# A change to a kernel

A Trainium2 kernel in Tile for eight cores. Each change is traced through the code before it is run; then its result is given, and at the end why.

## The reference

~~~python
import jax, jax.numpy as jnp
from jax import lax
import numpy as np
D_MODEL = 2048
BATCH = 1
SEQ = 512
DEPTH = 1
CHUNK = 64
Q_BLOCK = 128
HEAD_DIM = 128
N_HEADS = 4
BRANCH_W = N_HEADS * HEAD_DIM
N_BRANCH = 3
LEFT_CHUNKS = 8
BAND = (LEFT_CHUNKS + 1) * CHUNK
MAX_REL = 128
N_REL = 2 * MAX_REL + 1
QKVG_COLS = N_BRANCH * 4 * BRANCH_W
IN_COLS = QKVG_COLS + N_HEADS + N_BRANCH * D_MODEL
EPS = 1e-6
NEG = -1e30
kernel_name = "hybrid_fox_chunkrel_stickbreak_gated"
def rmsnorm(x, g):
    xf = x.astype(jnp.float32)
    y = xf * lax.rsqrt(jnp.mean(xf * xf, axis=-1, keepdims=True) + EPS)
    return (y * g.astype(jnp.float32)).astype(x.dtype)
def to_heads(t):
    b, s, _ = t.shape
    return t.reshape(b, s, N_HEADS, HEAD_DIM).transpose(0, 2, 1, 3)
def from_heads(o):
    b, h, s, d = o.shape
    return o.transpose(0, 2, 1, 3).reshape(b, s, h * d)
def to_blocks(t, size):
    b, h, s, d = t.shape
    return t.reshape(b, h, s // size, size, d).transpose(2, 0, 1, 3, 4)
def from_blocks(o):
    nb, b, h, size, d = o.shape
    return o.transpose(1, 2, 0, 3, 4).reshape(b, h, nb * size, d)
def forgetting_attention(q, k, v, f_logit):
    b, h, s, d = q.shape
    nb = s // Q_BLOCK
    scale = d ** -0.5
    log_f = jax.nn.log_sigmoid(f_logit.astype(jnp.float32))
    c = jnp.cumsum(log_f, axis=1).transpose(0, 2, 1)
    outs = []
    for i in range(nb):
        lo, hi = i * Q_BLOCK, (i + 1) * Q_BLOCK
        logits = jnp.einsum('bhqd,bhkd->bhqk', q[:, :, lo:hi], k[:, :, :hi]).astype(jnp.float32) * scale
        logits = logits + c[:, :, lo:hi, None] - c[:, :, None, :hi]
        mask = jnp.arange(hi)[None, :] <= jnp.arange(lo, hi)[:, None]
        logits = jnp.where(mask, logits, NEG)
        p = jax.nn.softmax(logits, axis=-1).astype(v.dtype)
        outs.append(jnp.einsum('bhqk,bhkd->bhqd', p, v[:, :, :hi]))
    return jnp.concatenate(outs, axis=2)
def chunked_relpos_attention(q, k, v, rel_bias):
    b, h, s, d = q.shape
    nc = s // CHUNK
    scale = d ** -0.5
    pad = LEFT_CHUNKS * CHUNK
    kp = jnp.pad(k, ((0, 0), (0, 0), (pad, 0), (0, 0)))
    vp = jnp.pad(v, ((0, 0), (0, 0), (pad, 0), (0, 0)))
    qi_pos = jnp.arange(CHUNK)
    band_pos = jnp.arange(BAND)
    rel = pad + qi_pos[:, None] - band_pos[None, :]
    idx = jnp.clip(rel, -MAX_REL, MAX_REL) + MAX_REL
    bias = rel_bias[:, idx].astype(jnp.float32)
    def chunk(args):
        qc, ci = args
        start = ci * CHUNK
        kb = lax.dynamic_slice_in_dim(kp, start, BAND, axis=2)
        vb = lax.dynamic_slice_in_dim(vp, start, BAND, axis=2)
        logits = jnp.einsum('bhqd,bhkd->bhqk', qc, kb).astype(jnp.float32) * scale + bias
        valid = (start - pad + band_pos) >= 0
        logits = jnp.where(valid, logits, NEG)
        p = jax.nn.softmax(logits, axis=-1).astype(v.dtype)
        return jnp.einsum('bhqk,bhkd->bhqd', p, vb)
    o = lax.map(chunk, (to_blocks(q, CHUNK), jnp.arange(nc)))
    return from_blocks(o)
def stick_breaking_attention(q, k, v):
    b, h, s, d = q.shape
    nb = s // Q_BLOCK
    scale = d ** -0.5
    ar = jnp.arange(Q_BLOCK)
    upper = (ar[:, None] >= ar[None, :]).astype(jnp.float32)
    hp = lax.Precision.HIGHEST
    outs = []
    for i in range(nb):
        nk = i + 1
        lo, hi = i * Q_BLOCK, nk * Q_BLOCK
        z = jnp.einsum('bhqd,bhkd->bhqk', q[:, :, lo:hi], k[:, :, :hi]).astype(jnp.float32) * scale
        mask = jnp.arange(hi)[None, :] < jnp.arange(lo, hi)[:, None]
        lk = jnp.where(mask, jax.nn.log_sigmoid(-z), 0.0).reshape(b, h, Q_BLOCK, nk, Q_BLOCK)
        r_in = jnp.einsum('bhqnk,kj->bhqnj', lk, upper, precision=hp)
        tot = r_in[..., 0]
        nbk = jnp.arange(nk)
        later_m = (nbk[:, None] > nbk[None, :]).astype(jnp.float32)
        later = jnp.einsum('bhqm,mn->bhqn', tot, later_m, precision=hp)
        r = (r_in + later[..., None]).reshape(b, h, Q_BLOCK, hi)
        a = jnp.where(mask, jnp.exp(z + r), 0.0).astype(v.dtype)
        outs.append(jnp.einsum('bhqk,bhkd->bhqd', a, v[:, :, :hi]))
    return jnp.concatenate(outs, axis=2)
def hybrid_layer(x, norm_g, w_in, b_f, b_gate, qk_norm_g, rel_bias, w_up, w_out):
    b, s, _ = x.shape
    hn = rmsnorm(x, norm_g)
    proj = jnp.einsum('bsd,dc->bsc', hn, w_in)
    br = proj[..., :QKVG_COLS].reshape(b, s, N_BRANCH, 4, BRANCH_W)
    f_logit = proj[..., QKVG_COLS:QKVG_COLS + N_HEADS] + b_f
    gates = jax.nn.sigmoid(proj[..., QKVG_COLS + N_HEADS:] + b_gate).reshape(b, s, N_BRANCH, D_MODEL)
    qa = rmsnorm(to_heads(br[:, :, 0, 0]), qk_norm_g[0])
    ka = rmsnorm(to_heads(br[:, :, 0, 1]), qk_norm_g[1])
    ya = forgetting_attention(qa, ka, to_heads(br[:, :, 0, 2]), f_logit)
    qb = rmsnorm(to_heads(br[:, :, 1, 0]), qk_norm_g[2])
    kb = rmsnorm(to_heads(br[:, :, 1, 1]), qk_norm_g[3])
    yb = chunked_relpos_attention(qb, kb, to_heads(br[:, :, 1, 2]), rel_bias)
    yc = stick_breaking_attention(to_heads(br[:, :, 2, 0]), to_heads(br[:, :, 2, 1]),
                                  to_heads(br[:, :, 2, 2]))
    ys = jnp.stack([from_heads(ya), from_heads(yb), from_heads(yc)], axis=2)
    ys = ys * jax.nn.silu(br[:, :, :, 3])
    up = jnp.einsum('bsnw,nwd->bsnd', ys, w_up)
    merged = jnp.sum(gates * up, axis=2)
    return x + jnp.einsum('bsd,de->bse', merged, w_out)
def setup_float32(seed: int = 0) -> dict:
    key = jax.random.key(0)
    ks = jax.random.split(key, 10)
    f32 = jnp.float32
    x = jax.random.normal(ks[0], (BATCH, SEQ, D_MODEL), f32)
    norm_g = 1.0 + 0.02 * jax.random.normal(ks[1], (DEPTH, D_MODEL), f32)
    w_in = jax.random.normal(ks[2], (DEPTH, D_MODEL, IN_COLS), f32) * D_MODEL ** -0.5
    b_f = 3.0 + 0.1 * jax.random.normal(ks[3], (DEPTH, N_HEADS), f32)
    b_gate = 0.02 * jax.random.normal(ks[4], (DEPTH, N_BRANCH * D_MODEL), f32)
    qk_norm_g = 1.0 + 0.02 * jax.random.normal(ks[5], (DEPTH, 4, HEAD_DIM), f32)
    rel_bias = 0.5 * jax.random.normal(ks[6], (DEPTH, N_HEADS, N_REL), f32)
    w_up = jax.random.normal(ks[7], (DEPTH, N_BRANCH, BRANCH_W, D_MODEL), f32) * BRANCH_W ** -0.5
    w_out = jax.random.normal(ks[8], (DEPTH, D_MODEL, D_MODEL), f32) * D_MODEL ** -0.5
    return {"x": x, "norm_g": norm_g, "w_in": w_in, "b_f": b_f, "b_gate": b_gate,
            "qk_norm_g": qk_norm_g, "rel_bias": rel_bias, "w_up": w_up, "w_out": w_out}
def reference_float32(x, norm_g, w_in, b_f, b_gate, qk_norm_g, rel_bias, w_up, w_out):
    for layer in range(DEPTH):
        x = hybrid_layer(x, norm_g[layer], w_in[layer], b_f[layer], b_gate[layer],
                         qk_norm_g[layer], rel_bias[layer], w_up[layer], w_out[layer])
    return x
_drawn_inputs = setup_float32
def setup_float32(seed=0):
    import zlib
    import numpy as np
    out = dict(_drawn_inputs(seed))
    spreads = {}
    factors = {'norm_g': 7.098, 'b_f': 22.229, 'b_gate': 8.0, 'qk_norm_g': 8.0, 'rel_bias': 3.167}
    for name, (base, spread) in spreads.items():
        noise = np.random.default_rng([zlib.crc32(name.encode()), seed]).standard_normal(out[name].shape)
        drawn = base * np.exp(spread * noise) if base else spread * noise
        out[name] = __import__('jax').numpy.asarray(drawn.astype(out[name].dtype))
    for name, factor in factors.items():
        out[name] = (out[name] * factor).astype(out[name].dtype)
    return out
def setup_inputs():
    return {k: jnp.asarray(v).astype(jnp.bfloat16) for k, v in setup_float32(0).items()}
def reference(**inputs):
    out = reference_float32(**{k: v.astype(jnp.float32) for k, v in inputs.items()})
    return jax.tree.map(lambda v: v.astype(jnp.bfloat16), out)
~~~

## The kernel

This version passes the check below.

~~~python
import numpy as np
import concourse.bass as bass
from concourse import mybir
from concourse.libnrt import (
    PhysicalAddress,
    get_dma_mask_from_physical,
    logical_to_physical_core_id,
)
from concourse.kernels.custom_comms.operand import DstId, remote_transfer
F32 = mybir.dt.float32
BF = mybir.dt.bfloat16
HF = mybir.dt.float16
ACT = mybir.ActivationFunctionType
OP = mybir.AluOpType
NEG = -1e30
G8 = [list(range(8))]
EPS = 1e-6
SCALE = 128.0 ** -0.5
def input_shard_spec():
    q = ("core_b", "hbm")
    return {
        "x": (None, "core_a", None),
        "b_f": (None, q),
        "rel_bias": (None, q, None),
        "w_up": (None, None, None, q),
        "w_out": (None, None, q),
    }
def _phys(arm, rank):
    base = arm.logical - arm.logical % 8
    return logical_to_physical_core_id(base + rank, arm.node_id_4, trn_type="TRN2")
def _engines(mask, taken, n):
    free = [e for e in range(16) if (mask & ~taken) >> e & 1][:n]
    assert len(free) == n, (hex(mask), hex(taken), n)
    return sum(1 << e for e in free)
def send(tc, name, dst_of, targets_of, src, per, n_in, dst_all, expected=3000):
    with tc.collective(replica_groups=G8, shared_outs=[dst_all], sems=1, stream=name) as cc:
        (recv,) = cc.sems
        for arm in tc.SwitchCoreId([mybir.EngineType.Pool], n=256):
            me = arm.logical % 8
            transfers, taken = [], 0
            for t in targets_of(me):
                pd = _phys(arm, t)
                m = _engines(get_dma_mask_from_physical(arm.pa.phys, pd), taken, per)
                taken |= m
                pa = PhysicalAddress.from_phys(pd)
                transfers.append(
                    remote_transfer(
                        dst_ids=[DstId(rid=pa.rid, pnc=pa.pnc)],
                        dma_engine_mask=m,
                        remote_sem=recv.sem,
                        src=src,
                        dst=dst_of(me, t),
                    )
                )
            cc.remote_dma_fused(transfers)
            if n_in(me):
                cc.wait_inc(recv, n_in(me), acquire=[dst_all], expected_ns=expected)
def kernel(tc, ins, outs):
    nc = tc.nc
    x, w_in = ins["x"], ins["w_in"]
    out = outs[0]
    table = np.zeros((2, 1), np.float32)
    table[0, 0] = NEG
    etab = nc.inline_tensor(table)
    text = nc.dram_tensor("text_ext", [1, 512], BF)
    with (
        tc.sbuf_pool(name="c", bufs=1) as cp,
        tc.sbuf_pool(name="s", bufs=2) as sp,
        tc.sbuf_pool(name="w", bufs=3) as wp,
        tc.psum_pool(name="mm", bufs=3) as pm,
        tc.psum_pool(name="lg", bufs=2) as plg,
        tc.psum_pool(name="tr", bufs=2) as ptr,
        tc.psum_pool(name="sm", bufs=1) as psm,
    ):
        pid = nc.sync.partition_id()
        hp = nc.sync.snap(pid % 4)
        he = nc.sync.snap(pid // 4)
        rel = [hp] + [nc.sync.snap((hp + i) % 4) for i in (1, 2, 3)]
        nc.scalar.preload_act_table_set("natural_log_exp_and_others")
        bulk = []
        def load(depth, **kw):
            d = nc.sync.dma_start(**kw)
            if len(bulk) >= depth:
                tc.add_manual_dep(
                    d.ins, bulk[-depth].ins.name,
                    mybir.DependencyInfo(mybir.DependencyClass.Sync, mybir.DependencyReason.DATA),
                    reason="bound the bytes queued on the DMA engines",
                )
            bulk.append(d)
        xt = cp.tile([128, 2, 2048], BF, name="xt", tag="xt")
        for tb in range(2):
            nc.sync.dma_start(out=xt[:, tb, :], in_=x[0, tb * 128:(tb + 1) * 128, :])
        rows = cp.tile([32, 128], BF, name="rows")
        nc.scalar.dma_start(out=rows[0:16, :], in_=ins["norm_g"][0].rearrange("(k p) -> k p", p=128))
        nc.scalar.dma_start(out=rows[16:20, :], in_=ins["qk_norm_g"][0])
        bg = ins["b_gate"][0].rearrange("(n q t p) -> q n t p", n=3, q=4, p=128)
        for n in range(3):
            nc.sync.dma_start(
                out=rows[20 + 4 * n:24 + 4 * n, :],
                in_=bg[bass.ds(hp, 1), n].rearrange("q t p -> (q t) p"),
            )
        em = cp.tile([128, 1], F32, name="em")
        nc.sync.dma_start(out=em[:], in_=etab[bass.ds(he, 1), :].broadcast_to([128, 1]))
        wv = w_in[0].rearrange("(k p) c -> p k c", p=128)
        wq = {}
        order = (2, 0, 1)
        wg = cp.tile([128, 3, 16, 512], BF, name="wg")
        wf = cp.tile([128, 16, 1], BF, name="wf")
        def load_gate(n):
            for k in range(0, 16, 4):
                load(3, out=wg[:, n, k:k + 4, :],
                     in_=wv[:, k:k + 4, bass.ds(hp * 512 + (6148 + n * 2048), 512)])
        for n in order:
            wq[n] = wp.tile([128, 16, 4, 128], BF, name=f"wq{n}", tag="w")
            src = wv[:, :, n * 2048:(n + 1) * 2048].rearrange("p k (c j) -> p k c j", c=4)
            step = 4 if n == 2 else 8
            for k in range(0, 16, step):
                for c in range(4):
                    load(5 if n == 2 else 3, out=wq[n][:, k:k + step, c, :],
                         in_=src[:, k:k + step, c, bass.ds(hp * 128, 128)])
            if n == 2:
                load_gate(2)
                nc.sync.dma_start(out=wf[:], in_=wv[:, :, bass.ds(hp + 6144, 1)], allow_slow_non_contiguous=True)
        load_gate(0)
        load_gate(1)
        bfb = cp.tile([128, 1], BF, name="bfb")
        nc.gpsimd.dma_start(out=bfb[:], in_=ins["b_f"][:, :].broadcast_to([128, 1]))
        tcb = cp.tile([128, 1], BF, name="tcb")
        rb = ins["rel_bias"]
        nc.gpsimd.dma_start(out=tcb[:], in_=rb[0, :, 256:257].broadcast_to([128, 1]))
        trow = cp.tile([1, 512], BF, name="trow")
        nc.gpsimd.memset(trow[:], 0.0)
        nc.gpsimd.dma_start(out=trow[:, 0:257], in_=rb[0, :, :])
        nc.gpsimd.tensor_scalar(trow[:, 257:512], trow[:, 257:512], trow[:, 256:257], None, OP.add)
        nc.gpsimd.dma_start(out=text[:, :], in_=trow[:])
        hank = cp.tile([128, 256], BF, name="hank")
        nc.gpsimd.dma_start(out=hank[:], in_=bass.AP(text, 1, [[1, 128], [1, 256]]))
        def eye(dt, name, anti=False):
            t = cp.tile([128, 128], dt, name=name)
            nc.gpsimd.memset(t[:], 0.0)
            nc.gpsimd.affine_select(
                out=t[:], in_=t[:], compare_op=OP.not_equal, fill=1.0,
                base=-127 if anti else 0, pattern=[[1 if anti else -1, 128]], channel_multiplier=1,
            )
            return t
        epsb = cp.tile([128, 1], F32, name="epsb")
        nc.vector.memset(epsb[:], EPS)
        idh, idb, ida = eye(HF, "idh"), eye(BF, "idb"), eye(BF, "ida", True)
        tri = cp.tile([128, 256], F32, name="tri")
        nc.gpsimd.memset(tri[:], 1.0)
        nc.gpsimd.affine_select(out=tri[:, 0:128], in_=tri[:, 0:128], compare_op=OP.is_ge, fill=0.0,
                                base=0, pattern=[[1, 128]], channel_multiplier=-1)
        ntri = cp.tile([128, 256], F32, name="ntri")
        nc.gpsimd.memset(ntri[:], -1.0)
        nc.gpsimd.affine_select(out=ntri[:, 128:256], in_=ntri[:, 128:256], compare_op=OP.is_gt, fill=0.0,
                                base=0, pattern=[[-1, 128]], channel_multiplier=1)
        dA = cp.tile([128, 128], F32, name="dA")
        nc.gpsimd.memset(dA[:], 0.0)
        nc.gpsimd.affine_select(out=dA[:], in_=dA[:], compare_op=OP.is_ge, fill=NEG,
                                base=0, pattern=[[-1, 128]], channel_multiplier=1)
        zero = cp.tile([128, 512], F32, name="zero")
        nc.gpsimd.memset(zero[:], 0.0)
        one = cp.tile([128, 128], F32, name="one")
        nc.gpsimd.memset(one[:], 1.0)
        bC = [cp.tile([128, 512], BF, name=f"bC{q}") for q in range(2)]
        for q in range(2):
            nc.gpsimd.tensor_scalar(bC[q][:, 0:256], zero[:, 0:256], em[:], None, OP.add)
            o = 256 + 128 * q
            if q:
                nc.gpsimd.memset(bC[q][:, 256:384], 0.0)
            nc.gpsimd.affine_select(out=bC[q][:, o:o + 128], in_=zero[:, 0:128], compare_op=OP.is_gt, fill=NEG,
                                    base=0, pattern=[[-1, 128]], channel_multiplier=1)
        ss = cp.tile([128, 2, 2], F32, name="ss")
        rr = cp.tile([128, 2], F32, name="rr")
        xn = cp.tile([128, 2, 2048], HF, name="xn", tag="xn")
        for tb in range(2):
            r = rr[:, tb:tb + 1]
            nc.scalar.activation(xn[:, tb, 0:1024], xt[:, tb, 0:1024], ACT.Square, accum_out=ss[:, tb, 0:1])
            nc.vector.tensor_tensor_reduce(xn[:, tb, 1024:2048], xt[:, tb, 1024:2048], xt[:, tb, 1024:2048], 1.0, 0.0,
                                           OP.mult, OP.add, ss[:, tb, 1:2])
            nc.vector.tensor_tensor(r, ss[:, tb, 0:1], ss[:, tb, 1:2], OP.add)
            nc.scalar.activation(r, r, ACT.Ln, bias=epsb[:], scale=1.0 / 2048)
            nc.scalar.activation(r, r, ACT.Exp, scale=-0.5)
            nc.vector.tensor_scalar(xn[:, tb, :], xt[:, tb, :], r, None, OP.mult)
        cols = cp.tile([128, 32], F32, name="cols")
        pt = ptr.tile([128, 32], BF, name="tr")
        nc.tensor.transpose(pt[:], rows[:], idb[0:32, 0:32])
        nc.vector.tensor_copy(cols[:], pt[:])
        qsc = cp.tile([128, 4], F32, name="qsc")
        nc.vector.tensor_copy(qsc[:], cols[:, 16:20])
        for j in (0, 2):
            nc.vector.tensor_scalar(qsc[:, j:j + 1], cols[:, 16 + j:17 + j], SCALE, None, OP.mult)
        hb = cp.tile([128, 12], F32, name="hb")
        nc.vector.tensor_scalar(hb[:], cols[:, 20:32], 0.5, None, OP.mult)
        hn = cp.tile([128, 16, 256], HF, name="hn")
        for k0 in (0, 8):
            for tb in range(2):
                pt = ptr.tile([128, 8, 128], HF, name="tr")
                for j in range(8):
                    nc.tensor.transpose(pt[:, j, :], xn[:, tb, (k0 + j) * 128:(k0 + j + 1) * 128], idh[:])
                dst = hn[:, k0:k0 + 8, tb * 128:(tb + 1) * 128]
                if k0 == 0 or tb == 0:
                    nc.vector.tensor_tensor(dst, pt[:], cols[:, k0:k0 + 8].unsqueeze(2).broadcast_to([128, 8, 128]), OP.mult)
                else:
                    for j in range(8):
                        nc.scalar.activation(dst[:, j, :], pt[:, j, :], ACT.Copy, scale=cols[:, k0 + j:k0 + j + 1])
        bB = [cp.tile([128, 512], BF, name=f"bB{q}") for q in range(2)]
        pt = ptr.tile([128, 2, 128], BF, name="tr")
        for j in range(2):
            nc.tensor.transpose(pt[:, j, :], hank[:, j * 128:(j + 1) * 128], ida[:])
        toep = cp.tile([128, 2, 128], F32, name="toep")
        nc.vector.tensor_copy(toep[:], pt[:])
        tcf = cp.tile([128, 1], F32, name="tcf")
        nc.gpsimd.tensor_tensor(tcf[:], tcb[:], em[:], OP.add)
        nc.gpsimd.tensor_scalar(bB[0][:, 0:128], zero[:, 0:128], tcf[:], None, OP.add)
        nc.gpsimd.tensor_scalar(bB[0][:, 128:256], toep[:, 1, :], em[:], None, OP.add)
        nc.gpsimd.tensor_scalar(bB[1][:, 0:256], zero[:, 0:256], tcf[:], None, OP.add)
        nc.gpsimd.tensor_copy(bB[1][:, 256:384], toep[:, 1, :])
        for q in range(2):
            o = 256 + 128 * q
            nc.gpsimd.tensor_copy(bB[q][:, o:o + 128], toep[:, 0, :])
            nc.gpsimd.memset(bB[q][0:64, o + 64:o + 128], NEG)
        qT = cp.tile([128, 3, 256], HF, name="qT")
        kvo = [cp.tile([128, 516], HF, name=f"kvo{n}") for n in range(3)]
        kvx = [cp.tile([128, 516], HF, name=f"kvx{n}") for n in range(3)]
        def kT(t):
            return t[:, 0:256]
        def vv(t):
            return t[:, 256:512].bitcast(BF).rearrange("p (b d) -> p b d", b=2)
        def spv(t):
            return t[:, 512:516].bitcast(F32)
        th = cp.tile([128, 3, 2, 4, 128], HF, name="th")
        def gates(n):
            for dt in range(4):
                ps = pm.tile([128, 512], F32, name="mm")
                for k in range(16):
                    nc.tensor.matmul(ps[:, 0:256], wg[:, n, k, dt * 128:(dt + 1) * 128], hn[:, k, :],
                                     start=(k == 0), stop=(k == 15))
                j = n * 4 + dt
                nc.scalar.activation(th[:, n, :, dt, :], ps[:, 0:256].rearrange("p (b s) -> p b s", b=2),
                                     ACT.Tanh, bias=hb[:, j:j + 1], scale=0.5)
        gr = cp.tile([128, 3, 2, 128], F32, name="gr")
        qk = cp.tile([128, 3, 2, 256], HF, name="qk")
        s8 = cp.tile([128, 3, 2, 2], F32, name="s8")
        jq = sp.tile([128, 128], BF, name="jq")
        for n in order:
            pss = []
            for tb in range(2):
                ps = pm.tile([128, 512], F32, name="mm")
                pss.append(ps)
            for k in range(16):
                for tb in range(2):
                    nc.tensor.matmul(pss[tb][:], hn[:, k, tb * 128:(tb + 1) * 128],
                                     wq[n][:, k].rearrange("p c j -> p (c j)"), start=(k == 0), stop=(k == 15))
            for tb in range(2):
                ps = pss[tb]
                if n == 2:
                    nc.vector.tensor_scalar(qk[:, n, tb, 0:128], ps[:, 0:128], SCALE, None, OP.mult)
                    nc.vector.tensor_copy(qk[:, n, tb, 128:256], ps[:, 128:256])
                else:
                    for c in range(2):
                        nc.scalar.activation(jq[:], ps[:, c * 128:(c + 1) * 128], ACT.Square,
                                             accum_out=s8[:, n, tb, c:c + 1])
                    sl = s8[:, n, tb, :]
                    nc.scalar.activation(sl, sl, ACT.Ln, bias=epsb[:], scale=1.0 / 128)
                    nc.scalar.activation(sl, sl, ACT.Exp, scale=-0.5)
                    for c in range(2):
                        nc.vector.tensor_scalar(qk[:, n, tb, c * 128:(c + 1) * 128], ps[:, c * 128:(c + 1) * 128],
                                                s8[:, n, tb, c:c + 1], None, OP.mult)
                nc.vector.tensor_copy(vv(kvo[n])[:, tb, :], ps[:, 256:384])
                nc.scalar.copy(gr[:, n, tb, :], ps[:, 384:512])
            pt = ptr.tile([128, 2, 2, 128], HF, name="tr")
            for c in range(2):
                for tb in range(2):
                    nc.tensor.transpose(pt[:, c, tb, :], qk[:, n, tb, c * 128:(c + 1) * 128], idh[:])
            if n == 2:
                nc.vector.tensor_copy(qT[:, n, :], pt[:, 0].rearrange("p b s -> p (b s)"))
                nc.vector.tensor_copy(kT(kvo[n]), pt[:, 1].rearrange("p b s -> p (b s)"))
            else:
                nc.vector.tensor_scalar(qT[:, n, :], pt[:, 0].rearrange("p b s -> p (b s)"), qsc[:, 2 * n:2 * n + 1], None, OP.mult)
                nc.vector.tensor_scalar(kT(kvo[n]), pt[:, 1].rearrange("p b s -> p (b s)"), qsc[:, 2 * n + 1:2 * n + 2], None, OP.mult)
            if n == 0:
                bff = cp.tile([128, 1], F32, name="bff")
                nc.vector.tensor_copy(bff[:], bfb[:])
                pf = psm.tile([128, 2], F32, name="sm")
                for tb in range(2):
                    for k in range(16):
                        nc.tensor.matmul(pf[:, tb:tb + 1], hn[:, k, tb * 128:(tb + 1) * 128], wf[:, k, :],
                                         start=(k == 0), stop=(k == 15))
                ff = sp.tile([128, 2], F32, name="ff")
                fa = sp.tile([128, 2], F32, name="fa")
                nc.vector.tensor_scalar(ff[:], pf[:], bff[:], None, OP.add)
                nc.scalar.activation(fa[:], ff[:], ACT.Abs)
                nc.scalar.activation(fa[:], fa[:], ACT.Exp, scale=-1.0)
                nc.scalar.activation(fa[:], fa[:], ACT.Ln, bias=1.0)
                nc.vector.tensor_scalar(ff[:], ff[:], -1.0, 0.0, OP.mult, OP.max)
                nc.vector.tensor_tensor(spv(kvo[0]), ff[:], fa[:], OP.add)
            w = 516 if n == 0 else 512
            send(tc, f"kv{n}", lambda me, t, n=n, w=w: kvx[n][:, 0:w], lambda me: [me ^ 4], kvo[n][:, 0:w], 8,
                 lambda me: 8, kvx[n][:, 0:w])
            if n == 2:
                gates(2)
        wu = wp.tile([128, 4, 3, 512], BF, name="wu", tag="w")
        wuv = ins["w_up"][0].rearrange("n (h p) c -> p h n c", p=128)
        for i in range(4):
            load(3, out=wu[:, i], in_=wuv[:, bass.ds(rel[i], 1)].rearrange("p h n c -> p (h n) c"))
        wo = wp.tile([128, 4, 4, 512], BF, name="wo", tag="w")
        wov = ins["w_out"][0].rearrange("(r t p) c -> p r t c", p=128, r=4)
        for i in range(4):
            load(3, out=wo[:, i], in_=wov[:, bass.ds(rel[i], 1)].rearrange("p r t c -> p (r t) c"))
        rcv = []
        for tb in range(2):
            rcv.append(cp.tile([128, 8, 512], BF, name=f"rcv{tb}", tag=("xt", "xn")[tb]))
            nc.gpsimd.memset(rcv[tb][:].rearrange("p r c -> p (r c)").bitcast(F32), 0.0)
        xr = cp.tile([128, 2, 512], BF, name="xr")
        nc.sync.dma_start(
            out=xr[:], in_=x[0].rearrange("(t p) c -> p t c", p=128)[:, :, bass.ds(hp * 512, 512)]
        )
        pc = plg.tile([128, 512], F32, name="lg")
        spb = cp.tile([128, 4, 128], F32, name="spb")
        for j in range(2):
            nc.vector.tensor_scalar(spb[:, j, :], one[:], spv(kvo[0])[:, j:j + 1], None, OP.mult)
            nc.vector.tensor_scalar(spb[:, 2 + j, :], one[:], spv(kvx[0])[:, j:j + 1], None, OP.mult)
        nc.tensor.matmul(pc[:, 256:512], spb[:, 0, :], tri[:], start=True, stop=False, skip_group_check=True)
        nc.tensor.matmul(pc[:, 384:512], spb[:, 1, :], tri[:, 0:128], start=False, stop=True, skip_group_check=True)
        nc.tensor.matmul(pc[:, 0:256], spb[:, 3, :], ntri[:], start=False, stop=False, skip_group_check=True)
        nc.tensor.matmul(pc[:, 0:128], spb[:, 2, :], ntri[:, 128:256], start=False, stop=True, skip_group_check=True)
        bA = [cp.tile([128, 512], F32, name=f"bA{q}") for q in range(2)]
        nc.vector.tensor_scalar(bA[0][:, 0:256], pc[:, 0:256], em[:], None, OP.add)
        nc.vector.tensor_tensor(bA[0][:, 256:384], pc[:, 256:384], dA[:], OP.add)
        nc.vector.tensor_copy(bA[1][:, 0:256], bA[0][:, 0:256])
        nc.vector.tensor_copy(bA[1][:, 256:384], pc[:, 256:384])
        nc.vector.tensor_tensor(bA[1][:, 384:512], pc[:, 384:512], dA[:], OP.add)
        ysT = cp.tile([128, 4, 3, 256], BF, name="ysT")
        yq = cp.tile([128, 3, 2, 128], BF, name="yq")
        for n in order:
            for q in range(2):
                nk = 384 + 128 * q
                lg = plg.tile([128, 512], F32, name="lg")
                lq = qT[:, n, q * 128:(q + 1) * 128]
                nc.tensor.matmul(lg[:, 0:256], lq, kT(kvx[n]), start=True, stop=True, skip_group_check=True)
                nc.tensor.matmul(lg[:, 256:nk], lq, kT(kvo[n])[:, 0:nk - 256], start=True, stop=True, skip_group_check=True)
                P = sp.tile([128, 512], HF, name="P")
                z = sp.tile([128, 512], F32, name="z")
                sc = sp.tile([128, 1], F32, name="sc")
                if n == 2:
                    a = sp.tile([128, 512], F32, name="a")
                    R = sp.tile([128, 512], F32, name="R")
                    nc.vector.tensor_tensor(z[:, 0:nk], lg[:, 0:nk], bC[q][:, 0:nk], OP.add)
                    nc.scalar.activation(a[:, 0:nk], z[:, 0:nk], ACT.Abs)
                    nc.scalar.activation(a[:, 0:nk], a[:, 0:nk], ACT.Exp, scale=-1.0)
                    nc.scalar.activation(a[:, 0:nk], a[:, 0:nk], ACT.Ln, bias=1.0)
                    nc.vector.scalar_tensor_tensor(a[:, 0:nk], z[:, 0:nk], 0.0, a[:, 0:nk], OP.max, OP.add)
                    nc.vector.tensor_tensor_scan(R[:, 0:nk][:, ::-1], a[:, 0:nk][:, ::-1], zero[:, 0:nk], 0.0, OP.add, OP.add)
                    nc.vector.tensor_tensor(z[:, 0:nk], z[:, 0:nk], R[:, 0:nk], OP.subtract)
                    nc.scalar.activation(P[:, 0:nk], z[:, 0:nk], ACT.Exp)
                else:
                    b = bA if n == 0 else bB
                    mx = sp.tile([128, 1], F32, name="mx")
                    sm = sp.tile([128, 1], F32, name="smt")
                    nc.vector.tensor_tensor_reduce(z[:, 0:nk], lg[:, 0:nk], b[q][:, 0:nk], 1.0, -3e38, OP.add, OP.max, mx[:])
                    nc.vector.tensor_scalar(mx[:], mx[:], -1.0, None, OP.mult)
                    nc.scalar.activation(P[:, 0:nk], z[:, 0:nk], ACT.Exp, bias=mx[:], accum_out=sm[:])
                    nc.vector.reciprocal(sc[:], sm[:])
                nb = nk // 128
                pt = ptr.tile([128, 4, 128], HF, name="tr")
                for j in range(nb):
                    nc.tensor.transpose(pt[:, j, :], P[:, j * 128:(j + 1) * 128], idh[:])
                PT = sp.tile([128, 4, 128], HF, name="PT")
                nc.vector.tensor_copy(PT[:, 0:nb, :], pt[:, 0:nb, :])
                po = psm.tile([128, 128], F32, name="sm")
                for j in range(nb):
                    v = vv(kvx[n])[:, j, :] if j < 2 else vv(kvo[n])[:, j - 2, :]
                    nc.tensor.matmul(po[:], PT[:, j, :], v, start=(j == 0), stop=(j == nb - 1))
                tg = sp.tile([128, 128], F32, name="tg")
                g = gr[:, n, q, :]
                nc.scalar.activation(tg[:], g, ACT.Tanh, scale=0.5)
                nc.vector.scalar_tensor_tensor(tg[:], tg[:], 1.0, g, OP.add, OP.mult)
                if n == 2:
                    nc.vector.tensor_tensor(yq[:, n, q, :], po[:], tg[:], OP.mult)
                else:
                    nc.vector.scalar_tensor_tensor(yq[:, n, q, :], po[:], sc[:], tg[:], OP.mult, OP.mult)
            pt = ptr.tile([128, 2, 128], BF, name="tr")
            for q in range(2):
                nc.tensor.transpose(pt[:, q, :], yq[:, n, q, :], idb[:])
            nc.vector.tensor_copy(ysT[:, 0, n, :], pt[:].rearrange("p b s -> p (b s)"))
        def group(me):
            return [me // 4 * 4 + (me + i) % 4 for i in (1, 2, 3)]
        send(tc, "ys", lambda me, t: ysT[:, (me - t) % 4], group, ysT[:, 0], 5, lambda me: 15, ysT[:, 1:4])
        gates(0)
        gates(1)
        mT = cp.tile([128, 2, 4, 4, 128], BF, name="mT")
        for tb in range(2):
            for dh in range(2):
                acc = sp.tile([128, 3, 2, 128], F32, name="acc")
                for n in range(3):
                    ps = pm.tile([128, 512], F32, name="mm")
                    pv = ps[:, 0:256].rearrange("p (b s) -> p b s", b=2)
                    for d in range(2):
                        dt = 2 * dh + d
                        for i in range(4):
                            nc.tensor.matmul(pv[:, d, :], wu[:, i, n, dt * 128:(dt + 1) * 128],
                                             ysT[:, i, n, tb * 128:(tb + 1) * 128], start=(i == 0), stop=(i == 3),
                                             skip_group_check=True)
                    nc.vector.scalar_tensor_tensor(acc[:, n], th[:, n, tb, 2 * dh:2 * dh + 2, :], 1.0, pv, OP.add, OP.mult)
                nc.vector.tensor_tensor(acc[:, 0], acc[:, 0], acc[:, 1], OP.add)
                nc.vector.tensor_tensor(mT[:, tb, 0, 2 * dh:2 * dh + 2, :], acc[:, 0], acc[:, 2], OP.add)
            send(tc, f"mg{tb}", lambda me, t, tb=tb: mT[:, tb, (me - t) % 4], group, mT[:, tb, 0], 5,
                 lambda me: 15, mT[:, tb, 1:4])
        ob = cp.tile([128, 2, 512], BF, name="ob")
        for tb in range(2):
            ps = pm.tile([128, 512], F32, name="mm")
            for i in range(4):
                for dt in range(4):
                    nc.tensor.matmul(ps[:], mT[:, tb, i, dt, :], wo[:, i, dt, :],
                                     start=(i == 0 and dt == 0), stop=(i == 3 and dt == 3))
            nc.vector.scalar_tensor_tensor(ob[:, tb, :], ps[:], 0.25, xr[:, tb, :], OP.mult, OP.add)
            send(tc, f"out{tb}", lambda me, t, tb=tb: rcv[tb][:, me], lambda me: [0], ob[:, tb, :], 8,
                 lambda me: 64 if me == 0 else 0, rcv[tb][:])
            for e in range(2):
                eng = nc.sync if e == 0 else nc.scalar
                eng.dma_start(
                    out=out[0, e * 256 + tb * 128:e * 256 + (tb + 1) * 128, :].rearrange("p (r c) -> p r c", r=4),
                    in_=rcv[tb][:, e * 4:(e + 1) * 4, :],
                )
~~~

## The check

Each version is built for the chip and then run in the instruction-level simulator with its race detector on. The run must end, and the outputs must be finite and agree with the reference within bounds. A version can fail by a data race, a semaphore race, a deadlock, NaN or inf, wrong values, a read of memory that it has not written, or a refusal by the build. The simulator fills memory that was never written with NaN and refuses most reads of bytes that still belong to an earlier tile. Tile gives a tile its slot at its first write; tiles of one tag take their slots in the order in which the code first writes them, while other ready work may be reordered; a deadlock over slots is found when the kernel is built.

## Change 1, to the kernel above

~~~diff
--- before.py
+++ after.py
@@ -59,8 +59,7 @@
     nc = tc.nc
     x, w_in = ins["x"], ins["w_in"]
     out = outs[0]
-    table = np.zeros((2, 1), np.float32)
-    table[0, 0] = NEG
+    table = np.array([[NEG, 0.0], [0.0, 1.0]], np.float32)
     etab = nc.inline_tensor(table)
     text = nc.dram_tensor("text_ext", [1, 512], BF)
     with (
@@ -99,8 +98,8 @@
                 out=rows[20 + 4 * n:24 + 4 * n, :],
                 in_=bg[bass.ds(hp, 1), n].rearrange("q t p -> (q t) p"),
             )
-        em = cp.tile([128, 1], F32, name="em")
-        nc.sync.dma_start(out=em[:], in_=etab[bass.ds(he, 1), :].broadcast_to([128, 1]))
+        em = cp.tile([128, 2], F32, name="em")
+        nc.sync.dma_start(out=em[:], in_=etab[bass.ds(he, 1), :].broadcast_to([128, 2]))
         wv = w_in[0].rearrange("(k p) c -> p k c", p=128)
         wq = {}
         order = (2, 0, 1)
@@ -143,8 +142,8 @@
                 base=-127 if anti else 0, pattern=[[1 if anti else -1, 128]], channel_multiplier=1,
             )
             return t
-        epsb = cp.tile([128, 1], F32, name="epsb")
-        nc.vector.memset(epsb[:], EPS)
+        mhalf = cp.tile([128, 2], F32, name="mhalf")
+        nc.vector.memset(mhalf[:], -0.5)
         idh, idb, ida = eye(HF, "idh"), eye(BF, "idb"), eye(BF, "ida", True)
         tri = cp.tile([128, 256], F32, name="tri")
         nc.gpsimd.memset(tri[:], 1.0)
@@ -158,17 +157,16 @@
         nc.gpsimd.memset(dA[:], 0.0)
         nc.gpsimd.affine_select(out=dA[:], in_=dA[:], compare_op=OP.is_ge, fill=NEG,
                                 base=0, pattern=[[-1, 128]], channel_multiplier=1)
-        zero = cp.tile([128, 512], F32, name="zero")
+        zero = cp.tile([128, 512], BF, name="zero")
         nc.gpsimd.memset(zero[:], 0.0)
         one = cp.tile([128, 128], F32, name="one")
         nc.gpsimd.memset(one[:], 1.0)
-        bC = [cp.tile([128, 512], BF, name=f"bC{q}") for q in range(2)]
+        iC = [cp.tile([128, 512], BF, name=f"iC{q}") for q in range(2)]
         for q in range(2):
-            nc.gpsimd.tensor_scalar(bC[q][:, 0:256], zero[:, 0:256], em[:], None, OP.add)
+            nc.gpsimd.memset(iC[q][:], 1.0)
+            nc.gpsimd.tensor_scalar(iC[q][:, 0:256], iC[q][:, 0:256], em[:, 1:2], None, OP.mult)
             o = 256 + 128 * q
-            if q:
-                nc.gpsimd.memset(bC[q][:, 256:384], 0.0)
-            nc.gpsimd.affine_select(out=bC[q][:, o:o + 128], in_=zero[:, 0:128], compare_op=OP.is_gt, fill=NEG,
+            nc.gpsimd.affine_select(out=iC[q][:, o:o + 128], in_=iC[q][:, o:o + 128], compare_op=OP.is_gt, fill=0.0,
                                     base=0, pattern=[[-1, 128]], channel_multiplier=1)
         ss = cp.tile([128, 2, 2], F32, name="ss")
         rr = cp.tile([128, 2], F32, name="rr")
@@ -179,8 +177,8 @@
             nc.vector.tensor_tensor_reduce(xn[:, tb, 1024:2048], xt[:, tb, 1024:2048], xt[:, tb, 1024:2048], 1.0, 0.0,
                                            OP.mult, OP.add, ss[:, tb, 1:2])
             nc.vector.tensor_tensor(r, ss[:, tb, 0:1], ss[:, tb, 1:2], OP.add)
-            nc.scalar.activation(r, r, ACT.Ln, bias=epsb[:], scale=1.0 / 2048)
-            nc.scalar.activation(r, r, ACT.Exp, scale=-0.5)
+            nc.gpsimd.tensor_scalar(r, r, 1.0 / 2048, EPS, OP.mult, OP.add)
+            nc.gpsimd.tensor_tensor(r, r, mhalf[:, 0:1], OP.pow)
             nc.vector.tensor_scalar(xn[:, tb, :], xt[:, tb, :], r, None, OP.mult)
         cols = cp.tile([128, 32], F32, name="cols")
         pt = ptr.tile([128, 32], BF, name="tr")
@@ -211,9 +209,9 @@
         toep = cp.tile([128, 2, 128], F32, name="toep")
         nc.vector.tensor_copy(toep[:], pt[:])
         tcf = cp.tile([128, 1], F32, name="tcf")
-        nc.gpsimd.tensor_tensor(tcf[:], tcb[:], em[:], OP.add)
+        nc.gpsimd.tensor_tensor(tcf[:], tcb[:], em[:, 0:1], OP.add)
         nc.gpsimd.tensor_scalar(bB[0][:, 0:128], zero[:, 0:128], tcf[:], None, OP.add)
-        nc.gpsimd.tensor_scalar(bB[0][:, 128:256], toep[:, 1, :], em[:], None, OP.add)
+        nc.gpsimd.tensor_scalar(bB[0][:, 128:256], toep[:, 1, :], em[:, 0:1], None, OP.add)
         nc.gpsimd.tensor_scalar(bB[1][:, 0:256], zero[:, 0:256], tcf[:], None, OP.add)
         nc.gpsimd.tensor_copy(bB[1][:, 256:384], toep[:, 1, :])
         for q in range(2):
@@ -239,6 +237,22 @@
                 j = n * 4 + dt
                 nc.scalar.activation(th[:, n, :, dt, :], ps[:, 0:256].rearrange("p (b s) -> p b s", b=2),
                                      ACT.Tanh, bias=hb[:, j:j + 1], scale=0.5)
+        def forget():
+            bff = cp.tile([128, 1], F32, name="bff")
+            nc.vector.tensor_copy(bff[:], bfb[:])
+            pf = psm.tile([128, 2], F32, name="sm")
+            for tb in range(2):
+                for k in range(16):
+                    nc.tensor.matmul(pf[:, tb:tb + 1], hn[:, k, tb * 128:(tb + 1) * 128], wf[:, k, :],
+                                     start=(k == 0), stop=(k == 15))
+            ff = sp.tile([128, 2], F32, name="ff")
+            fa = sp.tile([128, 2], F32, name="fa")
+            nc.vector.tensor_scalar(ff[:], pf[:], bff[:], None, OP.add)
+            nc.scalar.activation(fa[:], ff[:], ACT.Abs)
+            nc.scalar.activation(fa[:], fa[:], ACT.Exp, scale=-1.0)
+            nc.scalar.activation(fa[:], fa[:], ACT.Ln, bias=1.0)
+            nc.vector.tensor_scalar(ff[:], ff[:], -1.0, 0.0, OP.mult, OP.max)
+            nc.vector.tensor_tensor(spv(kvo[0]), ff[:], fa[:], OP.add)
         gr = cp.tile([128, 3, 2, 128], F32, name="gr")
         qk = cp.tile([128, 3, 2, 256], HF, name="qk")
         s8 = cp.tile([128, 3, 2, 2], F32, name="s8")
@@ -262,8 +276,8 @@
                         nc.scalar.activation(jq[:], ps[:, c * 128:(c + 1) * 128], ACT.Square,
                                              accum_out=s8[:, n, tb, c:c + 1])
                     sl = s8[:, n, tb, :]
-                    nc.scalar.activation(sl, sl, ACT.Ln, bias=epsb[:], scale=1.0 / 128)
-                    nc.scalar.activation(sl, sl, ACT.Exp, scale=-0.5)
+                    nc.gpsimd.tensor_scalar(sl, sl, 1.0 / 128, EPS, OP.mult, OP.add)
+                    nc.gpsimd.tensor_tensor(sl, sl, mhalf[:], OP.pow)
                     for c in range(2):
                         nc.vector.tensor_scalar(qk[:, n, tb, c * 128:(c + 1) * 128], ps[:, c * 128:(c + 1) * 128],
                                                 s8[:, n, tb, c:c + 1], None, OP.mult)
@@ -279,26 +293,11 @@
             else:
                 nc.vector.tensor_scalar(qT[:, n, :], pt[:, 0].rearrange("p b s -> p (b s)"), qsc[:, 2 * n:2 * n + 1], None, OP.mult)
                 nc.vector.tensor_scalar(kT(kvo[n]), pt[:, 1].rearrange("p b s -> p (b s)"), qsc[:, 2 * n + 1:2 * n + 2], None, OP.mult)
-            if n == 0:
-                bff = cp.tile([128, 1], F32, name="bff")
-                nc.vector.tensor_copy(bff[:], bfb[:])
-                pf = psm.tile([128, 2], F32, name="sm")
-                for tb in range(2):
-                    for k in range(16):
-                        nc.tensor.matmul(pf[:, tb:tb + 1], hn[:, k, tb * 128:(tb + 1) * 128], wf[:, k, :],
-                                         start=(k == 0), stop=(k == 15))
-                ff = sp.tile([128, 2], F32, name="ff")
-                fa = sp.tile([128, 2], F32, name="fa")
-                nc.vector.tensor_scalar(ff[:], pf[:], bff[:], None, OP.add)
-                nc.scalar.activation(fa[:], ff[:], ACT.Abs)
-                nc.scalar.activation(fa[:], fa[:], ACT.Exp, scale=-1.0)
-                nc.scalar.activation(fa[:], fa[:], ACT.Ln, bias=1.0)
-                nc.vector.tensor_scalar(ff[:], ff[:], -1.0, 0.0, OP.mult, OP.max)
-                nc.vector.tensor_tensor(spv(kvo[0]), ff[:], fa[:], OP.add)
             w = 516 if n == 0 else 512
             send(tc, f"kv{n}", lambda me, t, n=n, w=w: kvx[n][:, 0:w], lambda me: [me ^ 4], kvo[n][:, 0:w], 8,
                  lambda me: 8, kvx[n][:, 0:w])
             if n == 2:
+                forget()
                 gates(2)
         wu = wp.tile([128, 4, 3, 512], BF, name="wu", tag="w")
         wuv = ins["w_up"][0].rearrange("n (h p) c -> p h n c", p=128)
@@ -326,7 +325,7 @@
         nc.tensor.matmul(pc[:, 0:256], spb[:, 3, :], ntri[:], start=False, stop=False, skip_group_check=True)
         nc.tensor.matmul(pc[:, 0:128], spb[:, 2, :], ntri[:, 128:256], start=False, stop=True, skip_group_check=True)
         bA = [cp.tile([128, 512], F32, name=f"bA{q}") for q in range(2)]
-        nc.vector.tensor_scalar(bA[0][:, 0:256], pc[:, 0:256], em[:], None, OP.add)
+        nc.vector.tensor_scalar(bA[0][:, 0:256], pc[:, 0:256], em[:, 0:1], None, OP.add)
         nc.vector.tensor_tensor(bA[0][:, 256:384], pc[:, 256:384], dA[:], OP.add)
         nc.vector.tensor_copy(bA[1][:, 0:256], bA[0][:, 0:256])
         nc.vector.tensor_copy(bA[1][:, 256:384], pc[:, 256:384])
@@ -344,16 +343,14 @@
                 z = sp.tile([128, 512], F32, name="z")
                 sc = sp.tile([128, 1], F32, name="sc")
                 if n == 2:
-                    a = sp.tile([128, 512], F32, name="a")
-                    R = sp.tile([128, 512], F32, name="R")
-                    nc.vector.tensor_tensor(z[:, 0:nk], lg[:, 0:nk], bC[q][:, 0:nk], OP.add)
-                    nc.scalar.activation(a[:, 0:nk], z[:, 0:nk], ACT.Abs)
-                    nc.scalar.activation(a[:, 0:nk], a[:, 0:nk], ACT.Exp, scale=-1.0)
-                    nc.scalar.activation(a[:, 0:nk], a[:, 0:nk], ACT.Ln, bias=1.0)
-                    nc.vector.scalar_tensor_tensor(a[:, 0:nk], z[:, 0:nk], 0.0, a[:, 0:nk], OP.max, OP.add)
-                    nc.vector.tensor_tensor_scan(R[:, 0:nk][:, ::-1], a[:, 0:nk][:, ::-1], zero[:, 0:nk], 0.0, OP.add, OP.add)
-                    nc.vector.tensor_tensor(z[:, 0:nk], z[:, 0:nk], R[:, 0:nk], OP.subtract)
-                    nc.scalar.activation(P[:, 0:nk], z[:, 0:nk], ACT.Exp)
+                    t = sp.tile([128, 512], F32, name="t")
+                    R = sp.tile([128, 516], F32, name="R")
+                    nc.gpsimd.memset(R[:, nk:nk + 1], 1.0)
+                    nc.scalar.activation(z[:, 0:nk], lg[:, 0:nk], ACT.Sigmoid)
+                    nc.vector.tensor_tensor(z[:, 0:nk], z[:, 0:nk], iC[q][:, 0:nk], OP.mult)
+                    nc.vector.tensor_scalar(t[:, 0:nk], z[:, 0:nk], -1.0, 1.0, OP.mult, OP.add)
+                    nc.vector.tensor_tensor_scan(R[:, 0:nk][:, ::-1], t[:, 0:nk][:, ::-1], zero[:, 0:nk], 1.0, OP.mult, OP.add)
+                    nc.vector.tensor_tensor(P[:, 0:nk], z[:, 0:nk], R[:, 1:nk + 1], OP.mult)
                 else:
                     b = bA if n == 0 else bB
                     mx = sp.tile([128, 1], F32, name="mx")
~~~

### Trace

1. The hunks in order.
 - `table`/`etab`: [2,1] becomes [2,2]. `em` becomes [128,2].
 - `epsb` becomes `mhalf` [128,2], filled with -0.5 by VectorE.
 - `zero` goes from F32 to BF. `bC` becomes `iC`, a multiplicative 0/1 mask.
 - The `rr` norm moves from Ln/Exp on ScalarE to two GpSimd instructions (`OP.pow`).
 - `em[:]` becomes `em[:, 0:1]` in `tcf`, `bB` and `bA`.
 - The forget block becomes `forget()`, called after the `kv2` send instead of before the `kv0` send. It uses PSUM tag `sm` and tags `ff`, `fa`, `bff`.
 - The `s8` norm moves to GpSimd.
 - The stick-breaking branch uses Sigmoid and a product scan. Tag `a` goes, `t` arrives, and `R` becomes 516 wide.

2. Table. `etab[bass.ds(he, 1), :]` is [1,2], broadcast to [128,2]. For he=0 the row is [NEG, 0.0]; for he=1 it is [0.0, 1.0]. Column 0 equals the old table, so `em[:, 0:1]` carries the same addend. Every use left of `em` names one column: `tcf`, `bB[0]`, `bA[0]`, and `iC` with `em[:, 1:2]`. No full-width `em[:]` remains as a scalar. Closed.

3. Removed names. `epsb` fed four activations as a bias in two places, both replaced. `bC` was read only in the n == 2 branch, which is rewritten. `a` is gone with its readers. `zero` is still read by the `bB` tensor_scalars, whose outputs are BF, and by the scan; a BF zero is exactly zero. No name dangles.

4. `iC`. For q=0: memset to 1, columns 0:256 times 0 or 1, o=256, affine_select on 256:384 with value p - j > 0 kept, else 0.0. That is key < query, strict, as in the reference `mask`. nk=384, so columns 384:512 are not read. For q=1: o=384, columns 256:384 stay 1, nk=512. For he=0 the received 256 keys are in the future and multiply by 0. Each in-place step runs on GpSimd over the same partitions, so core k reads only what core k wrote. The Trainium skill's GPSIMD page warns only where a different core wrote the partitions. Closed.

5. Is the norm by pow the same value? `r` becomes r/2048 + 1e-6, then raised to `mhalf` = -0.5: the same (mean + eps)^-0.5. Shapes: r [128,1] against `mhalf[:, 0:1]`; `sl` [128,2] against `mhalf[:]` [128,2]. `mhalf` is fully written by its memset. Operands are F32 in SBUF, none in PSUM, so GpSimd may touch them. The base is positive, so no NaN. Whether GpSimd's elementwise instruction takes `OP.pow` the Trainium skill does not say. It is an elementwise ALU operation on two F32 tensors, and the printed lines show nothing against it; a residual risk remains.

6. Can the new Pool work deadlock with the sends, which also sit on Pool? Pool holds `send kv2` with `cc.wait_inc(recv, 8)`, and the n=0 pow comes after it. The wait needs the peer's `kv2` transfer, which needs the peer's `kvo[2]`. n=2 takes the branch without `s8`, so of the two pow steps `kvo[2]` depends only on the one for `rr`, earlier on Pool. For `kv0`: the `s8` pow for n=0 precedes `send kv0`, and it needs only `kv2` to have completed. `kv1` likewise. Both sides send in order 2, 0, 1, so each wait is met by a send with no later dependency. The cost is latency, not a cycle.

7. `forget()`. It is defined after `kvo`, `spv`, `psm` and before the loop; `wf`, `hn`, `bfb` exist and have writers. It writes `kvo[0][:, 512:516]`, viewed as two F32. The `kv0` send with w=516 follows in the code and reads those bytes, as does `spb`. `kT(kvo[0])` writes 0:256 and `vv` 256:512: disjoint. For PE the matmuls need `wf`, whose DMA follows `load_gate(2)` in the code and waits on no PE result. `pf` takes the single `sm` slot and is released after `ff`; the first `po` comes later in code, as before. `ff` and `fa` are one tile each. Does the earlier place leave any wait without its producer? `bfb` comes from a DMA on the GpSimd queue in the preamble, ahead of all sends. Closed.

8. Stick-breaking algebra. The reference gives exp(z_j + sum over k>=j of log sigmoid(-z_k)). Since exp(z)·sigmoid(-z) = sigmoid(z), this is sigmoid(z_j) · product over k>j of (1 - sigmoid(z_k)). Code: `z` = sigmoid × mask, `t` = 1 - z, `R[j]` = t[j]·R[j+1] + 0 with initial 1.0, through both reversed views. `P[j]` = z[j]·R[j+1]. Trips at nk=384: j=383 reads R[384], the memset 1.0; j=200 reads R[201]; j=0 reads R[1]. At nk=512, j=511 reads R[512], inside the 516 columns. A masked key gives z=0, t=1. This agrees term by term.

9. Does 1 - sigmoid in F32 lose too much? hn is roughly 7 times unit scale, so logits of tens occur. For z=20 the true value is 2e-9 and the computed one is 0 or about 6e-8. That factor scales later weights by an absolute error near 1e-7, far below BF output resolution. Underflow goes to 0; every factor is within about [0,1], so no overflow or inf. `P` in HF was HF before.

10. Legality and memory. Sigmoid is in the Trainium skill's ScalarE list of functions; its set differs from the preloaded one, and that page states that a pass puts a load before each activation needing one. ScalarE reads `lg` from PSUM in F32, allowed; columns 0:nk are written by the two matmuls. The scan's two inputs and outputs are SBUF at partition 0, so the different-quadrant hang does not arise. The scan accumulates in F32 output. `R[:, nk:nk+1]` (Pool) and `R[:, 0:nk]` (VectorE) are disjoint, and Tile orders the multiply behind both.

11. Slots: `R` has two buffers and two uses, first writes in code order q=0, q=1. `t` replaces `a` at equal size. `R` grows 32 bytes a buffer, `zero` shrinks 1024 bytes: net less space. The new Pool memset needs nothing, so it adds no cycle even behind the kv sends.

12. Weighing: nothing reached a fault. The riskiest new access is `R[:, 1:nk + 1]`, closed by `nc.gpsimd.memset(R[:, nk:nk + 1], 1.0)`. The leftover doubt is a build refusal of `OP.pow` on GpSimd. The forecast is a pass.

Verdict before the run: it passes the check (chance of passing: 84 in 100).

### Result

The version passed the check.

## Why change 1 passed

A near version produced NaN or inf:

~~~text
concourse.bass_interp.WorkerFailure: Worker process crashed during simulation: 2 (exit code 1), 4 (exit code 1), 8 (exit code 1)
Worker 2 raised bass_rust.NonfiniteError: dt.float32@lg_2198_set:[[512, 128], [1, 384]]_acted has 2078 nonfinite elements, 4.227701822916666%
(The other workers' errors are in this exception's `raised`, and on stderr.)
~~~

From that version to this one:

~~~diff
--- before.py
+++ after.py
@@ -60,5 +60,5 @@
     x, w_in = ins["x"], ins["w_in"]
     out = outs[0]
-    table = np.array([[NEG, -NEG], [0.0, 1.0]], np.float32)
+    table = np.array([[NEG, 0.0], [0.0, 1.0]], np.float32)
     etab = nc.inline_tensor(table)
     text = nc.dram_tensor("text_ext", [1, 512], BF)
@@ -76,5 +76,5 @@
         he = nc.sync.snap(pid // 4)
         rel = [hp] + [nc.sync.snap((hp + i) % 4) for i in (1, 2, 3)]
-        nc.scalar.preload_act_table_set("exp_and_others")
+        nc.scalar.preload_act_table_set("natural_log_exp_and_others")
         bulk = []
         def load(depth, **kw):
@@ -167,5 +167,5 @@
             nc.gpsimd.tensor_scalar(iC[q][:, 0:256], iC[q][:, 0:256], em[:, 1:2], None, OP.mult)
             o = 256 + 128 * q
-            nc.gpsimd.affine_select(out=iC[q][:, o:o + 128], in_=iC[q][:, o:o + 128], compare_op=OP.is_gt, fill=-NEG,
+            nc.gpsimd.affine_select(out=iC[q][:, o:o + 128], in_=iC[q][:, o:o + 128], compare_op=OP.is_gt, fill=0.0,
                                     base=0, pattern=[[-1, 128]], channel_multiplier=1)
         ss = cp.tile([128, 2, 2], F32, name="ss")
@@ -347,7 +347,6 @@
                     R = sp.tile([128, 516], F32, name="R")
                     nc.gpsimd.memset(R[:, nk:nk + 1], 1.0)
-                    nc.scalar.activation(z[:, 0:nk], lg[:, 0:nk], ACT.Exp, scale=-1.0)
-                    nc.vector.scalar_tensor_tensor(z[:, 0:nk], z[:, 0:nk], 1.0, iC[q][:, 0:nk], OP.add, OP.mult)
-                    nc.vector.reciprocal(z[:, 0:nk], z[:, 0:nk])
+                    nc.scalar.activation(z[:, 0:nk], lg[:, 0:nk], ACT.Sigmoid)
+                    nc.vector.tensor_tensor(z[:, 0:nk], z[:, 0:nk], iC[q][:, 0:nk], OP.mult)
                     nc.vector.tensor_scalar(t[:, 0:nk], z[:, 0:nk], -1.0, 1.0, OP.mult, OP.add)
                     nc.vector.tensor_tensor_scan(R[:, 0:nk][:, ::-1], t[:, 0:nk][:, ::-1], zero[:, 0:nk], 1.0, OP.mult, OP.add)
~~~

The likeliest break was overflow in the stick-breaking branch, since its queries and keys are not normalised. The near version had `nc.scalar.activation(z[:, 0:nk], lg[:, 0:nk], ACT.Exp, scale=-1.0)`, which is infinite in F32 once a logit is below about -88.7.

The message fits that line. It names an `lg` view of 128 by 384 after the activation, the shape of q=0 with nk=384, and 2078 of 49152 elements is 4.2277 %. The fault is therefore met before the near version's reciprocal could turn infinity into 0.

`ACT.Sigmoid` maps the same logits into [0, 1], so no later factor can overflow. The deciding rule comes from F32 range and the message: a nonfinite result of an activation fails even if the final value would have been finite.

The mask changes with it. For masked keys the near version divided by a value scaled by 1e30; a product of that scale could also leave F32 range (not run separately). The passing version multiplies by 0.0 or 1.0, through `[[NEG, 0.0], [0.0, 1.0]]` and `fill=0.0`. A masked key then gives z = 0 and t = 1, the neutral factor of the scan.

The algebra holds: `P` is sigmoid(z_j) times the product of 1 - sigmoid(z_k) over later keys, with `R[:, nk:nk + 1]` set to 1.0.

The trace in hindsight. The forecast was right. Steps 8 and 9 decided it: the product form is exact algebra and every factor lies in [0, 1].

Step 3 is false: "`epsb` fed four activations". It was the bias of two printed Ln activations, executed six times: two for `rr`, four for `s8`.

Step 6 is false: "it needs only `kv2` to have completed". `cc.wait_inc` holds no engine by default; later accesses of `kvx[2]` wait for the count, but the later Pool arithmetic of the `s8` norm touches none of it, so it does not wait for `kv2` to arrive. The absence of a cycle stands. "The cost is latency" rests on the same error.

The result settles the doubt of step 5 for the build and simulator: `OP.pow` in `nc.gpsimd.tensor_tensor` on these F32 tensors is accepted. A chip run is not run.

To carry over. When a sigmoid or softplus form is rewritten, check the range of each intermediate with the test's logits: an unnormalised exp(-z) overflows in F32 even where its reciprocal would be a harmless 0.
